# A change to a kernel

A Trainium2 kernel in raw Bass. Each change is traced through the code before it is run; then its result is given, and at the end why.

## The inputs

From the reference program:

~~~python
D_MODEL = 1024
BATCH = 1
SEQ = 512
DEPTH = 1
A_HEADS = 4
A_QK_DIM = 64
A_V_DIM = 128
A_WIDTH = A_HEADS * A_V_DIM
B_WIDTH = 512
B_CONV = 3
C_HEADDIM = 64
C_WIDTH = 512
C_HEADS = C_WIDTH // C_HEADDIM
C_GROUPS = 2
C_HPG = C_HEADS // C_GROUPS
C_STATE = 128
C_CONV = 4
C_CONV_CH = C_WIDTH + 2 * C_GROUPS * C_STATE
DT_MIN = 1e-3
DT_MAX = 1e-1
D_HEADS = 4
D_HEAD_DIM = 128
D_WIDTH = D_HEADS * D_HEAD_DIM
Q_BLOCK = 128
N_BRANCH = 4
BRANCH_WIDTH = 512
CHUNK = 64
D_FF = 2816
FFN_CONV = 3
EPS = 1e-6
NEG = -1e30
SPLITS = (A_HEADS * A_QK_DIM, A_HEADS * A_QK_DIM, A_WIDTH, A_WIDTH, A_HEADS, A_HEADS,
          B_WIDTH, B_WIDTH, B_WIDTH,
          C_WIDTH, C_CONV_CH, C_HEADS,
          D_WIDTH, D_WIDTH, D_WIDTH,
          N_BRANCH * D_MODEL)
P_IN = sum(SPLITS)
SPLIT_POINTS = tuple(int(v) for v in np.cumsum(SPLITS)[:-1])
kernel_name = 'hybrid_gated_mlstm_shortconv_ssd_stickbreak'
_drawn_inputs = setup_inputs
def setup_inputs(seed: int = 0) -> dict:
    key = jax.random.key(seed)
    ks = jax.random.split(key, 22)
    f32 = jnp.float32
    def nrm(k, shape, scale):
        return jax.random.normal(k, shape, f32) * scale
    def gain(k, shape):
        return 1.0 + 0.1 * jax.random.normal(k, shape, f32)
    dt0 = jnp.exp(jax.random.uniform(ks[9], (DEPTH, C_HEADS), f32, math.log(DT_MIN), math.log(DT_MAX)))
    return {
        'x': nrm(ks[0], (BATCH, SEQ, D_MODEL), 1.0),
        'mix_norm_g': gain(ks[1], (DEPTH, D_MODEL)),
        'w_in': nrm(ks[2], (DEPTH, D_MODEL, P_IN), D_MODEL ** -0.5),
        'a_igate_b': nrm(ks[3], (DEPTH, A_HEADS), 0.1),
        'a_fgate_b': jnp.linspace(3.0, 6.0, A_HEADS, dtype=f32)[None, :] + nrm(ks[4], (DEPTH, A_HEADS), 0.1),
        'a_norm_g': gain(ks[5], (DEPTH, A_WIDTH)),
        'b_conv_w': nrm(ks[6], (DEPTH, B_CONV, B_WIDTH), B_CONV ** -0.5),
        'c_conv_w': nrm(ks[7], (DEPTH, C_CONV, C_CONV_CH), C_CONV ** -0.5),
        'c_conv_b': nrm(ks[8], (DEPTH, C_CONV_CH), 0.02),
        'c_dt_bias': jnp.log(jnp.expm1(dt0)),
        'c_a_log': jnp.log(jax.random.uniform(ks[10], (DEPTH, C_HEADS), f32, 1.0, 16.0)),
        'c_d_skip': gain(ks[11], (DEPTH, C_HEADS)),
        'c_norm_g': gain(ks[12], (DEPTH, C_WIDTH)),
        'w_lift': nrm(ks[13], (DEPTH, N_BRANCH, BRANCH_WIDTH, D_MODEL), BRANCH_WIDTH ** -0.5),
        'w_out': nrm(ks[14], (DEPTH, D_MODEL, D_MODEL), D_MODEL ** -0.5),
        'ffn_norm_g': gain(ks[15], (DEPTH, D_MODEL)),
        'w_up': nrm(ks[16], (DEPTH, D_MODEL, 2 * D_FF), D_MODEL ** -0.5),
        'ffn_conv_w': nrm(ks[17], (DEPTH, FFN_CONV, 2 * D_FF), FFN_CONV ** -0.5),
        'ffn_conv_b': nrm(ks[18], (DEPTH, 2 * D_FF), 0.02),
        'w_down': nrm(ks[19], (DEPTH, D_FF, D_MODEL), D_FF ** -0.5),
        'final_norm_g': gain(ks[20], (D_MODEL,)),
    }
def setup_inputs(seed=0):
    import zlib
    import numpy as np
    out = dict(_drawn_inputs(seed))
    spreads = {}
    factors = {'a_igate_b': 8.0, 'c_conv_b': 5.022, 'ffn_conv_b': 4.88}
    for name, (base, spread) in spreads.items():
        noise = np.random.default_rng([zlib.crc32(name.encode()), seed]).standard_normal(out[name].shape)
        drawn = base * np.exp(spread * noise) if base else spread * noise
        out[name] = jnp.asarray(drawn.astype(out[name].dtype))
    for name, factor in factors.items():
        out[name] = (out[name] * factor).astype(out[name].dtype)
    return out
~~~

## The kernel

This version passes the check below. Parts that the changes do not touch are left out, as marked.

~~~python
from contextlib import ExitStack
import numpy as np
import concourse.bass as bass
from concourse import mybir
ALU = mybir.AluOpType
ACT = mybir.ActivationFunctionType
F32 = mybir.dt.float32
F32R = mybir.dt.float32r
P = 128
T = 512
D = 1024
KD = D // P
FF = 2816
NFF = FF // P
NB = T // P
BLK_W = [T - P * j for j in range(NB)]
BLK_O = [sum(BLK_W[:j]) for j in range(NB)]
PACK = sum(BLK_W)
EPS = 1e-6
NEG = -1e30
LINE = 512
NCOL = 4
SLICE = [(0, 256), (256, 512), (512, 1024)]
SLICE_OF = [0, 0, 1, 1, 2, 2, 2, 2]
A_HEADS, C_HEADS, D_HEADS = 4, 8, 4
A_SCALE = 64 ** -0.5
D_SCALE = 128 ** -0.5
U_DQ, U_DK, U_DV = 0, 4, 8
U_SMALL = 12
U_AQ, U_AK, U_AV, U_AO = 13, 15, 17, 21
U_XBC, U_GL_D, U_Z, U_B = 25, 33, 45, 49
U_GL_A, U_GL_B, U_GL_C = 61, 73, 85
U_OUT = 97
U_UP = U_OUT + KD
U_DOWN = U_UP + 2 * NFF
N_UNITS = U_DOWN + NFF
RING = 4
HALF = D // 2
GL = {U_GL_D: 0, U_GL_A: 1, U_GL_B: 0, U_GL_C: 1}
D_AT = [12 + 4 * h for h in range(D_HEADS)]
A_AT = [33 + 4 * h for h in range(A_HEADS)]
C_T = 52
C_AT = [C_T + 2 + 5 * (h // 2) + 2 * (h % 2) for h in range(C_HEADS)]
C_Y = [C_AT[2 * p + 1] + 2 for p in range(4)]
C_SQ = C_Y[3] + 2
V_MIX, V_FFN, V_FIN, V_AG = 0, 8, 16, 24
V_BCW, V_CCW, V_CCB, V_CNG, V_DSK = 28, 40, 72, 80, 84
V_FCW = 88
N_VEC = V_FCW + 4 * 2 * NFF
# ... lines 50 to 66 left out
def build(nc, w_stream, xT, vecs, rowsm, finrow, out_tok):
# ... lines 68 to 76 left out
    PEEL = 4
# ... lines 78 to 84 left out
    UPS = 2 * NFF - PEEL
    def gb(o):
        return (GB + X[1:] + X[:1])[bank_of[o]]
    ctx = ExitStack()
    base = 16512
    def at(name, shape, dt, offset):
        return nc.alloc_sbuf_tensor_at(name, shape, dt, offset=offset)
    class Map:
        def __init__(self, offset):
            self.at = offset
        def put(self, name, shape, dt=F32):
            size = 4 * int(np.prod(shape[1:]))
            t = at(name, shape, dt, self.at)
            self.at += (size + 31) // 32 * 32
            return t
    m = Map(base)
    raw = m.put("raw", [P, RING, 1024])
    w_hi = m.put("w_hi", [P, RING, 1024], F32R)
    w_lo = m.put("w_lo", [P, RING, 1024], F32R)
# ... lines 104 to 115 left out
    cst = m.put("cst", [P, 4])
# ... lines 117 to 171 left out
    f_si = g.put("f_si", [P, T])
    h_hi = g.put("h_hi", [P, NFF, T], F32R)
    assert g.at >= A0
    f_sq = g.put("f_sq", [P, T])
    f_ac = g.put("f_ac", [P, T])
    f_rs = g.put("f_rs", [P, T])
    H_LO = g.at
    h_lo = g.put("h_lo", [P, NFF, T], F32R)
    assert g.at <= Y1
    x1 = at("x1", [P, KD, T], F32, C0 + 5 * 4 * T)
    X1_FREE = (C0 + 5 * 4 * T - H_LO) // (4 * T)
    assert X1_FREE >= 2 and Y1 >= C0 + 13 * 4 * T
    x2 = at("x2", [P, NB, D], F32, base + 3 * RING * 4096)
    fin_bc = at("fin_bc", [P, D], F32, base + 3 * RING * 4096 + KD * 4 * T + 4 * 4 * T)
    TURN0 = 12
    x1_turned = at("x1_turned", [P, KD, T], F32, H_LO - NFF * 4 * T - 3 * 4 * T + TURN0 * 4 * T)
    assert X1_FREE <= TURN0
    xg, st = f_cv[:, 0, :, :], f_ac
    GB = [ctx.enter_context(nc.psum_tensor(f"gb{i}", [P, T], F32)) for i in range(4)]
    X = [ctx.enter_context(nc.psum_tensor(f"xb{i}", [P, T], F32)) for i in range(4)]
    DOWN_PS = X + [GB[(TILES0 + BANK0 + q) % 4] for q in range(4)]
    scr = nc.dram_tensor("scr_rows", [8, T], F32).ap()
    scr_x = nc.dram_tensor("scr_x", [T, D], F32).ap()
    scr_a = nc.dram_tensor("scr_a", [8, PACK], F32).ap()
    names = """raw0 raw1 raw2 raw3 x0 x1 x2 x3 x4 x5 x6 x7 head0_0 head1_0 head0_1 head1_1 head0_2 head1_2 head_hi head_lo vec_loaded vec_rest rsm_loaded built filled masks masks_r
        hi_ready lo_ready unit_done psum_read_dve psum_read_act act_own dve_own
        xg_hi xg_ready n1_sqr n1_acc n1_sum n1_rstd n1_xn n1_hi xn_ready
        merged_put merged_hi merged_ready
        dv_done d_scores d_masked d_soft_in d_soft d_sp_hi d_sp_lo d_suffix d_expo d_weights d_out d_hi d_lo
        g_sel g_sum g_split g_log g_rows g_en g_trans g_cols rows_out a_out
        a_nm a_en a_arg a_dec a_scores a_w a_wsum a_numden a_h a_sq a_sum a_rstd a_y a_hi a_lo
        b_hi b_lo x_tap z_made
        c_trans c_xdt c_cb c_cbm c_abc c_arg c_dec c_w c_y c_z c_sq c_acc c_sum c_rstd c_fin c_hi c_lo
        x_again x1_turned x1_out x1_back fin_loaded wo_hi wo_xg_ready wo_sq wo_acc n2_sum n2_rstd
        f_tap f_tap1 f_conv f_silu f_h f_hi f_lo o_part o_add o_sq o_gain o_rstd o_fin0 o_fin1
        out_stored""".split()
    S = {n: ctx.enter_context(nc.semaphore(n)) for n in names}
    block = ctx.enter_context(nc.Block())
    def fh(h):
        return slice(h * HALF, h * HALF + HALF)
    def gain(v, k):
        return vec[:, v + k:v + k + 1]
    def mg(k):
        return (y_hi0[:, k, :], y_lo0[:, k, :]) if k < 4 else (xn_hi[:, k, :], xn_lo[:, k, :])
    def x1g(k):
        return (xn_hi[:, k, :], xn_lo[:, k, :]) if k < 4 else (y_hi1[:, k - 4, :], y_lo1[:, k - 4, :])
    def merged_at(s):
        return {U_GL_C + 4: (0, 1), U_GL_C + 7: (2, 3), U_OUT - 1: (4, 5), U_OUT: (6, 7)}.get(s, ())
    def blk(j):
        return slice(BLK_O[j], BLK_O[j] + BLK_W[j])
    def diag(j):
        return slice(BLK_O[j], BLK_O[j] + P)
    @block.sync
    def _(sp):
        def head(u, n):
            c = slice(*SLICE[n])
            sp.dma_start(raw[:, u, c], w_stream[u][:, c]).then_inc(S[f"head{u}_{n}"], 16)
        head(0, 0)
        for k in range(KD):
            sp.dma_start(x_in[:, k, :], xT[:, k, :]).then_inc(S[f"x{k}"], 16)
            if k == 0:
                head(1, 0)
            elif k in (2, 3):
                head(0, k - 1)
                head(1, k - 1)
        for r in (2, 3):
            sp.dma_start(raw[:, r, :], w_stream[r]).then_inc(S[f"raw{r}"], 16)
        sp.dma_start(vec[:, V_BCW:], vecs[:, V_BCW:]).then_inc(S["vec_rest"], 16)
        with sp.Fori(1, N_UNITS // RING) as i:
            for r in range(RING):
                sp.wait_ge(S["lo_ready"], RING * i - RING + r + 1)
                sp.dma_start(raw[:, r, :], w_stream[RING * i + r]).then_inc(S[f"raw{r}"], 16)
        for u in range(N_UNITS // RING * RING, N_UNITS):
            sp.wait_ge(S["lo_ready"], u - RING + 1)
            sp.dma_start(raw[:, u % RING, :], w_stream[u]).then_inc(S[f"raw{u % RING}"], 16)
        for tt in range(NB):
            sp.wait_ge(S["o_fin0"], tt + 1)
            sp.dma_start(out_tok[:, tt, fh(0)], x2[:, tt, fh(0)]).then_inc(S["out_stored"], 16)
            if tt < NB - 1:
                sp.wait_ge(S["o_fin1"], tt + 1)
                sp.dma_start(out_tok[:, tt, fh(1)], x2[:, tt, fh(1)]).then_inc(S["out_stored"], 16)
        sp.wait_ge(S["out_stored"], 16 * 2 * NB)
    @block.gpsimd
    def _(pool):
        pool.memset(ones[:], 1.0).then_inc(S["built"], 1)
        pool.memset(cst[:, 0:1], 1.0).then_inc(S["built"], 1)
        pool.memset(cst[:, 1:2], EPS).then_inc(S["built"], 1)
        pool.dma_start(rsm[:], rowsm).then_inc(S["rsm_loaded"], 16)
        pool.wait_ge(S["n1_rstd"], 1)
        for k in range(KD):
            pool.tensor_tensor(x_in[:, k, :], x_in[:, k, :], stg[:, 1, :], ALU.mult).then_inc(S["n1_xn"], 1)
        pool.memset(ident[:], 0.0).then_inc(S["filled"], 1)
        pool.memset(tri[:], 1.0).then_inc(S["filled"], 1)
        pool.memset(causal[:], 1.0).then_inc(S["filled"], 1)
        pool.wait_ge(S["filled"], 3)
        pool.affine_select(out=ident[:], in_=ident[:], compare_op=ALU.not_equal, fill=1.0, base=0,
                           pattern=[[-1, P]], channel_multiplier=1).then_inc(S["masks"], 1)
        pool.affine_select(out=tri[:], in_=tri[:], compare_op=ALU.is_ge, fill=0.0, base=0,
                           pattern=[[-1, P]], channel_multiplier=1).then_inc(S["masks"], 1)
        pool.affine_select(out=causal[:], in_=causal[:], compare_op=ALU.is_ge, fill=0.0, base=0,
                           pattern=[[1, P]], channel_multiplier=-1).then_inc(S["masks"], 1)
        pool.wait_ge(S["unit_done"], U_DV)
        pool.memset(negm[:], 0.0).then_inc(S["filled"], 1)
        pool.memset(g_x[:], 0.0).then_inc(S["masks"], 1)
        pool.memset(g_row[:], 0.0).then_inc(S["masks"], 1)
        for h in range(A_HEADS):
            z0 = 64 * (1 - h % 2)
            pool.wait_ge(S["masks"], 5 + h)
            pool.memset(aq[z0:z0 + 64, h, :], 0.0).then_inc(S["masks"], 1)
        pool.wait_ge(S["masks"], 9)
        pool.wait_ge(S["filled"], 4)
        pool.affine_select(out=negm[:], in_=negm[:], compare_op=ALU.is_ge, fill=NEG, base=-1,
                           pattern=[[1, T]], channel_multiplier=-1).then_inc(S["masks"], 1)
        pool.wait_ge(S["unit_done"], U_SMALL + 1)
        pool.memset(g_one[:], 1.0).then_inc(S["masks"], 1)
        pool.wait_ge(S["g_rows"], 1)
        pool.wait_ge(S["g_en"], 1)
        pool.dma_start(scr.rearrange("(w h) t -> h w t", h=4), g_nm[:, :, :]).then_inc(S["rows_out"], 16)
        pool.dma_start(scr_a, a_run[32:40, :]).then_inc(S["a_out"], 16)
        pool.wait_ge(S["rows_out"], 16)
        pool.wait_ge(S["a_out"], 16)
        for h in range(A_HEADS):
            if h:
                pool.wait_ge(S["a_arg"], 4 * h)
            pool.dma_start(nmb[:], scr[h:h + 1, :].to_broadcast([P, T])).then_inc(S["a_nm"], 16)
            if h:
                pool.wait_ge(S["a_h"], h)
            pool.dma_start(enb[:], scr[4 + h:5 + h, :].to_broadcast([P, T])).then_inc(S["a_en"], 16)
        for h in range(C_HEADS):
            if h:
                pool.wait_ge(S["c_arg"], 4 * h)
            else:
                pool.wait_ge(S["a_y"], 2 * A_HEADS)
            pool.dma_start(abc[:], scr_a[h:h + 1, :].to_broadcast([P, PACK])).then_inc(S["c_abc"], 16)
        pool.wait_ge(S["c_lo"], 4)
        pool.dma_start(x1[:], xT).then_inc(S["x_again"], 16)
        pool.wait_ge(S["x1_out"], 16 * NB)
        pool.wait_ge(S["unit_done"], U_DOWN)
        pool.dma_start(x2[:], scr_x.rearrange("(b q) f -> q b f", b=NB)).then_inc(S["x1_back"], 16)
        pool.dma_start(fin_bc[:], finrow.to_broadcast([P, D])).then_inc(S["fin_loaded"], 16)
    @block.tensor
    def _(pe):
        def gemm(out, r, c0, rhs, ks, kk0=0, kstep=1, first=True, last_=True):
            for n, k in enumerate(ks):
                lo, hi = c0 + n * P, c0 + n * P + P
                for q, (w, x) in enumerate(((w_hi, 0), (w_hi, 1), (w_lo, 0))):
                    ins = pe.matmul(out, w[:, r, lo:hi], rhs(k)[x], start=(first and n == 0 and q == 0),
                                    stop=(last_ and n == len(ks) - 1 and q == 2))
            return ins
        def xn(k):
            return xn_hi[:, k, :], xn_lo[:, k, :]
        def xg(k):
            return y_hi[k // 4][:, k % 4, :], y_lo[k // 4][:, k % 4, :]
        def bank_free(o):
            before = [p for p in range(o) if bank_of[p] == bank_of[o]]
            if before:
                who, n = order[before[-1]]
                pe.wait_ge(S[f"psum_read_{who}"], n)
# ... lines 330 to 366 left out
                def yk(k):
                    return y_hi[s][:, k, :], y_lo[s][:, k, :]
# ... lines 369 to 384 left out
        def head(u, k, w, x, first, last_):
            return pe.matmul(GB[u][:, :], w[:, u, k * P:k * P + P], xg(k)[x], start=first, stop=last_)
        for k in range(KD):
            n = SLICE_OF[k]
            pe.wait_ge(S["xg_hi"], k + 1)
            for u in (0, 1):
                pe.wait_ge(*((S["hi_ready"], u + 1) if n == 2 else (S["head_hi"], 2 * n + u + 1)))
                head(u, k, w_hi, 0, k == 0, False)
            for u in (0, 1):
                pe.wait_ge(*((S["lo_ready"], u + 1) if n == 2 else (S["head_lo"], 2 * n + u + 1)))
                head(u, k, w_lo, 0, False, False)
            pe.wait_ge(S["xg_ready"], k + 1)
# ... lines 397 to 399 left out
        for u in range(U_OUT):
# ... lines 401 to 410 left out
            if u == 3:
# ... lines 412 to 414 left out
                pe.wait_ge(S["built"], 3)
                pe.matmul(X[0][:, :], ones[:], stg[:, 0, :], start=True, stop=True).then_inc(S["n1_sum"], 1)
                gemm(GB[u][:, :], u, 4 * P, xg, range(4, KD), first=False).then_inc(S["unit_done"], 1)
            if u == U_SMALL + 1:
                pe.wait_ge(S["g_sel"], 1)
                pe.wait_ge(S["psum_read_dve"], order[first_tile[U_SMALL]][1])
                pe.matmul(GB[3][0:96, :], sel[:], g_in[:], start=True, stop=True).then_inc(S["g_sum"], 1)
            if u == 22:
                pe.wait_ge(S["g_rows"], 1)
# ... lines 424 to 484 left out
            if u - 4 in A_AT:
# ... lines 486 to 489 left out
                else:
                    pe.wait_ge(S["a_rstd"], h)
                pe.matmul(GB[3][:, :], ones[:], t1[:, T:2 * T], start=True, stop=True).then_inc(S["a_sum"], 1)
            if u == C_T:
                pe.wait_ge(S["z_made"], 8)
# ... lines 495 to 509 left out
            if u in C_Y:
# ... lines 511 to 514 left out
                for j in range(NB):
                    for q, tt in enumerate((t0, t1)):
                        h = 2 * p + q
                        ins = pe.matmul(X[p % 2][64 * q:64 * q + 64, j * P:T], xdt[:, j, h * 64:h * 64 + 64],
                                        tt[:, blk(j)], start=(j == 0), stop=(j == NB - 1), skip_group_check=True)
                ins.then_inc(S["c_y"], 1)
            if u == C_SQ + 2:
                pe.wait_ge(S["c_acc"], 1)
                pe.wait_ge(S["a_rstd"], 4)
                pe.matmul(GB[3][:, :], ones[:], t0[:, 0:T], start=True, stop=True).then_inc(S["c_sum"], 1)
        for u in range(U_OUT, U_UP):
            pe.wait_ge(S["lo_ready"], u + 1)
# ... lines 527 to 532 left out
        for u in range(U_UP, U_UP + PEEL):
            pe.wait_ge(S["lo_ready"], u + 1)
            bank_free(first_tile[u])
            for k in range(KD):
                if u == U_UP:
                    pe.wait_ge(S["wo_xg_ready"], k + 1)
                    if k == KD - 1:
                        pe.wait_ge(S["wo_acc"], KD)
                        pe.matmul(X[0][:, :], ones[:], f_ac[:], start=True, stop=True).then_inc(S["n2_sum"], 1)
                ins = gemm(gb(first_tile[u])[:, :], u % RING, k * P, x1g, [k], first=(k == 0), last_=(k == KD - 1))
            ins.then_inc(S["unit_done"], 1)
        with pe.Fori(0, UPS // 4) as i:
            for q in range(4):
                pe.wait_ge(S["lo_ready"], U_UP + PEEL + 4 * i + q + 1)
                pe.wait_ge(S["psum_read_dve"], DVE0 - 3 + 4 * i + q)
                ins = gemm(GB[(TILES0 + BANK0 + q) % 4][:, :], (U_UP + q) % RING, 0, x1g, range(KD))
                ins.then_inc(S["unit_done"], 1)
        def down(k, tt, h, first=False, last_=False):
            for q, (x, w) in enumerate(((h_hi, w_hi), (h_hi, w_lo), (h_lo, w_hi))):
                ins = pe.matmul(DOWN_PS[2 * tt + h][:, :], x[:, k, tt * P:tt * P + P], w[:, (U_DOWN + k) % RING, fh(h)],
                                start=(first and q == 0), stop=(last_ and q == 2), skip_group_check=True)
            return ins
        BULK = NFF - RING
        for k in range(BULK):
            pe.wait_ge(S["lo_ready"], U_DOWN + k + 1)
            pe.wait_ge(S["f_lo"], k + 1)
            for tt in range(NB):
                for h in range(2):
                    if k == 0 and 2 * tt + h >= 4:
                        pe.wait_ge(S["psum_read_dve"], DVE0 + UPS - 4 + (2 * tt + h - 4) + 1)
                    ins = down(k, tt, h, first=(k == 0))
            ins.then_inc(S["unit_done"], 1)
        pe.wait_ge(S["f_lo"], NFF)
        for k in range(BULK, NFF):
            pe.wait_ge(S["lo_ready"], U_DOWN + k + 1)
            for h in range(2):
                ins = down(k, 0, h, last_=(k == NFF - 1))
                if k == NFF - 1:
                    ins.then_inc(S["o_part"], 1)
        for tt in range(1, NB):
            for h in range(2):
                for k in range(BULK, NFF):
                    ins = down(k, tt, h, last_=(k == NFF - 1))
                ins.then_inc(S["o_part"], 1)
    @block.scalar
    def _(act):
        own = [0]
        EXP_LN, SIGMOID, SILU = "natural_log_exp_and_others", "sigmoid_and_others", "silu_and_others"
        loaded = [None]
        def table(name):
            if loaded[0] != name:
                act.preload_act_table_set(name)
                loaded[0] = name
        def link(ins):
            own[0] = own[0] + 1
            ins.then_inc(S["act_own"], 1)
            act.wait_ge(S["act_own"], own[0])
        def hi(u, r, rep, n=1024):
            act.wait_ge(S[f"raw{r}"], 16 * rep + (0 if r < 2 else 16))
            act.activation(w_hi[:, r, 0:n], raw[:, r, 0:n], ACT.Copy).then_inc(S["hi_ready"], 1)
        def rstd(out, summed, n):
            table(EXP_LN)
            link(act.activation(out, summed, ACT.Ln, bias=cst[:, 1:2], scale=1.0 / n))
            return act.activation(out, out, ACT.Exp, scale=-0.5)
        act.dma_start(vec[:, 0:V_BCW], vecs[:, 0:V_BCW]).then_inc(S["vec_loaded"], 16)
        table(EXP_LN)
        def head(u, n):
            c = slice(*SLICE[n])
            act.wait_ge(S[f"head{u}_{n}"], 16)
            act.activation(w_hi[:, u, c], raw[:, u, c], ACT.Copy)\
                .then_inc(S["hi_ready" if n == 2 else "head_hi"], 1)
        def square(k):
            act.activation(sq1[:, k, :], x_in[:, k, :], ACT.Square).then_inc(S["n1_sqr"], 1)
        head(0, 0)
        act.wait_ge(S["vec_loaded"], 16)
        for k in range(KD):
            act.wait_ge(S[f"x{k}"], 16)
            act.activation(y_hi[k // 4][:, k % 4, :], x_in[:, k, :], ACT.Identity, scale=gain(V_MIX, k))\
                .then_inc(S["xg_hi"], 1)
            if k == 0:
# ... lines 613 to 621 left out
        def evac(u):
            if made[u][0] == 0:
                return
            o = first_tile[u]
            ps = gb(o)
            if U_AO <= u < U_AO + 4:
                table(SIGMOID)
                act.activation(ao[:, u - U_AO, :], ps[:, :], ACT.Sigmoid).then_inc(S["psum_read_act"], 1)
            elif U_Z <= u < U_Z + 4:
                if u == U_Z:
                    act.wait_ge(S["a_scores"], NB * A_HEADS)
                table(SILU)
                act.activation(zy[:, u - U_Z, :], ps[:, :], ACT.Silu).then_inc(S["psum_read_act"], 1)
            elif U_XBC <= u < U_XBC + 8:
                c = u - U_XBC
# ... lines 637 to 643 left out
                act.activation(stg[:, c % 2, :], ps[:, :], ACT.Identity, bias=vec[:, V_CCB + c:V_CCB + c + 1],
                               scale=vec[:, V_CCW + 4 * c + 3:V_CCW + 4 * c + 4]).then_inc(S["x_tap"], 1)
                for b in (c - 1, c) if c == 7 else (c - 1,) if c else ():
                    if b == 4:
# ... lines 648 to 650 left out
            for g in GL:
                if g <= u < g + 12 and (u - g) % 3 < 2:
# ... lines 653 to 659 left out
                    elif n >= 5:
                        act.wait_ge(S["merged_put"], 2 * (n - 5) + q + 1)
                    act.activation(gate[:, q, :], ps[:, :], ACT.Sigmoid).then_inc(S["psum_read_act"], 1)
        for u in range(U_OUT):
            act.wait_ge(S["unit_done"], u + 1)
# ... lines 665 to 669 left out
            if s - 4 in D_AT:
                h = D_AT.index(s - 4)
                table(EXP_LN)
                act.wait_ge(S["d_expo"], h + 1)
                act.activation(t1[:], t0[:], ACT.Exp).then_inc(S["d_weights"], 1)
            evac(u)
            if 2 <= u < 2 + KD // 2:
# ... lines 677 to 688 left out
            if s - 1 in D_AT:
# ... lines 690 to 695 left out
                link(act.activation(t1[:], t1[:], ACT.Exp, scale=-1.0))
                act.activation(t1[:], t1[:], ACT.Ln, bias=cst[:, 0:1]).then_inc(S["d_soft_in"], 1)
            if s - 2 in D_AT:
                h = D_AT.index(s - 2)
                act.wait_ge(S["d_soft"], h + 1)
                act.activation(sp_hi[:], t1[:], ACT.Copy).then_inc(S["d_sp_hi"], 1)
            if s == 15:
# ... lines 703 to 705 left out
                link(act.activation(g_ab[:], g_ab[:], ACT.Exp, scale=-1.0))
                act.activation(g_ab[:], g_ab[:], ACT.Ln, bias=cst[0:40, 0:1]).then_inc(S["g_log"], 1)
                act.activation(rsm[32:40, 3:4], rsm[32:40, 2:3], ACT.Exp).then_inc(S["g_log"], 1)
            if s == 20:
                table(EXP_LN)
                act.wait_ge(S["g_rows"], 1)
                act.activation(g_nm[:, 1, :], g_nm[:, 1, :], ACT.Exp).then_inc(S["g_en"], 1)
            if s in A_AT:
                h = A_AT.index(s)
                table(EXP_LN)
                act.wait_ge(S["a_arg"], 4 * (h + 1))
                act.activation(t0[:], t0[:], ACT.Exp).then_inc(S["a_dec"], 1)
            if s - 4 in A_AT:
                h = A_AT.index(s - 4)
                act.wait_ge(S["a_h"], h + 1)
                act.activation(t1[:, T:2 * T], t1[:, 0:T], ACT.Square).then_inc(S["a_sq"], 1)
            if s - 5 in A_AT:
                h = A_AT.index(s - 5)
                table(EXP_LN)
                act.wait_ge(S["a_sum"], h + 1)
                link(act.activation(t1[:, T:2 * T], GB[3][:, :], ACT.Ln,
                                    bias=cst[:, 1:2], scale=1.0 / P))
                act.activation(t1[:, T:2 * T], t1[:, T:2 * T], ACT.Exp, scale=-0.5).then_inc(S["a_rstd"], 1)
            if s - 6 in A_AT:
                h = A_AT.index(s - 6)
# ... lines 731 to 738 left out
            if s in C_AT:
# ... lines 740 to 742 left out
                act.wait_ge(S["c_arg"], 4 * (h + 1))
                act.activation(tt[:], tt[:], ACT.Exp).then_inc(S["c_dec"], 1)
            if s == C_SQ:
                act.wait_ge(S["c_y"], C_HEADS // 2)
# ... lines 747 to 762 left out
        for k in range(KD):
# ... lines 764 to 766 left out
            act.wait_ge(S["psum_read_dve"], order[first_tile[u]][1])
            act.activation(x1g(k)[0], x1[:, k, :], ACT.Identity, scale=gain(V_FFN, k)).then_inc(S["wo_hi"], 1)
            if k:
                act.wait_ge(S["wo_acc"], k)
            act.activation(f_sq[:], x1[:, k, :], ACT.Square).then_inc(S["wo_sq"], 1)
        def turn_out(b):
            act.dma_start(scr_x.rearrange("(t j) (k a i) -> a j k t i", j=32, a=4, i=32)[b],
                          x1_turned[32 * b:32 * b + 32, :, :].rearrange("j k (t i) -> j k t i", i=32))\
                .then_inc(S["x1_out"], 16)
        for q in range(PEEL):
            u = U_UP + q
            side, half = q % 2, q // 2
            if q:
                act.wait_ge(S["unit_done"], u + 1)
                hi(u + RING, u % RING, (u + RING) // RING)
            else:
                table(EXP_LN)
                act.wait_ge(S["n2_sum"], 1)
# ... lines 785 to 788 left out
            act.wait_ge(S["psum_read_dve"], order[first_tile[u]][1])
            act.activation(f_cv[:, half, side, :], f_sq[:], ACT.Identity, bias=fcw[:, q, 3:4],
                           scale=fcw[:, q, 2:3]).then_inc(S["f_tap"], 1)
            if side == 1:
                act.wait_ge(S["f_conv"], q)
                act.activation(f_si[:], f_cv[:, half, 0, :], ACT.Silu).then_inc(S["f_silu"], 1)
                act.wait_ge(S["f_h"], half + 1)
                act.activation(h_hi[:, half, :], f_cv[:, half, 1, :], ACT.Copy).then_inc(S["f_hi"], 1)
            act.wait_ge(S["x1_turned"], KD)
            turn_out(q)
        def hi_loop(u, r, i, n=1024):
            act.wait_ge(S["unit_done"], u + 1)
            hi(0, r, i, n)
        with act.Fori(0, UPS // 4) as i:
            for q in range(4):
                side, half = q % 2, q // 2
                hi_loop(U_UP + PEEL + 4 * i + q, (U_UP + q) % RING, (U_UP + PEEL + q + RING) // RING + i)
                tile, pair = PEEL + 4 * i + q, PEEL // 2 + 2 * i + half
                act.wait_ge(S["psum_read_dve"], DVE0 + 4 * i + q + 1)
                act.activation(f_cv[:, half, side, :], f_sq[:], ACT.Identity,
                               bias=fcw[:, tile, 3:4], scale=fcw[:, tile, 2:3]).then_inc(S["f_tap"], 1)
                if side == 1:
                    act.wait_ge(S["f_conv"], tile)
                    act.activation(f_si[:], f_cv[:, half, 0, :], ACT.Silu).then_inc(S["f_silu"], 1)
                    act.wait_ge(S["f_h"], pair + 1)
                    act.activation(h_hi[:, pair, :], f_cv[:, half, 1, :], ACT.Copy).then_inc(S["f_hi"], 1)
        for u in range(U_DOWN, N_UNITS - RING):
            act.wait_ge(S["unit_done"], u + 1)
            hi(u + RING, u % RING, (u + RING) // RING)
        table(EXP_LN)
        for tt in range(NB):
            for h in range(2):
                act.wait_ge(S["o_add"], 2 * tt + h + 1)
                act.activation(f_sq[:], x2[:, tt, fh(h)], ACT.Square, accum_out=st[:, 4 * tt + h:4 * tt + h + 1])\
                    .then_inc(S["o_sq"], 1)
                act.wait_ge(S["o_sq"], 2 * tt + h + 1)
                if h == 0:
                    link(act.activation(st[:, 4 * tt + 2:4 * tt + 3], st[:, 4 * tt:4 * tt + 1], ACT.Identity,
                                        bias=cst[:, 1:2], scale=1.0 / D))
            link(act.activation(st[:, 4 * tt + 3:4 * tt + 4], st[:, 4 * tt + 1:4 * tt + 2], ACT.Ln,
                                bias=st[:, 4 * tt + 2:4 * tt + 3], scale=1.0 / D))
            act.activation(st[:, 4 * tt + 3:4 * tt + 4], st[:, 4 * tt + 3:4 * tt + 4], ACT.Exp, scale=-0.5)\
                .then_inc(S["o_rstd"], 1)
            act.wait_ge(S["o_rstd"], tt + 1)
            act.wait_ge(S["o_gain"], tt + 1)
            act.activation(x2[:, tt, fh(1)], xg[:, tt % 2, :], ACT.Identity, scale=st[:, 4 * tt + 3:4 * tt + 4])\
                .then_inc(S["o_fin1"], 1)
        act.wait_ge(S["o_fin1"], NB)
        act.dma_start(out_tok[:, NB - 1, fh(1)], x2[:, NB - 1, fh(1)]).then_inc(S["out_stored"], 16)
    @block.vector
    def _(dve):
        own = [0]
        def link(ins):
            own[0] = own[0] + 1
            ins.then_inc(S["dve_own"], 1)
            dve.wait_ge(S["dve_own"], own[0])
        def lo(u, r, n=1024):
            dve.wait_ge(S["hi_ready"], u + 1)
            dve.tensor_tensor(w_lo[:, r, 0:n], raw[:, r, 0:n], w_hi[:, r, 0:n].bitcast(F32), ALU.subtract)\
                .then_inc(S["lo_ready"], 1)
        def small_gain(u, r):
            dve.wait_ge(S["hi_ready"], u + 1)
            dve.tensor_tensor(w_small[:], raw[:, r, :].rearrange("p (k c) -> p k c", k=KD)[:, :, 0:P // NCOL],
                              vec[:, V_MIX:V_MIX + KD].unsqueeze(2).to_broadcast([P, KD, P // NCOL]), ALU.mult)\
                .then_inc(S["lo_ready"], 1)
        def split_lo(out, x, high):
            return dve.tensor_tensor(out, x, high.bitcast(F32), ALU.subtract)
        def split_gain(out, x, v, k, high):
            return dve.scalar_tensor_tensor(out=out, in0=x, scalar=gain(v, k), in1=high.bitcast(F32),
                                            op0=ALU.mult, op1=ALU.subtract)
        def head(u, n):
            c = slice(*SLICE[n])
            dve.wait_ge(*((S["hi_ready"], u + 1) if n == 2 else (S["head_hi"], 2 * n + u + 1)))
            dve.tensor_tensor(w_lo[:, u, c], raw[:, u, c], w_hi[:, u, c].bitcast(F32), ALU.subtract)\
                .then_inc(S["lo_ready" if n == 2 else "head_lo"], 1)
        head(0, 0)
        head(1, 0)
# ... lines 866 to 882 left out
        def evac(u):
            n = made[u][0]
            if n == 0:
                return
            o = first_tile[u]
            ps = gb(o)
            def read(ins):
                ins.then_inc(S["psum_read_dve"], 1)
            if u < U_DK:
                if u == 0:
                    dve.wait_ge(S["n1_rstd"], 1)
                read(dve.scalar_tensor_tensor(out=dq[:, u, :], in0=ps[:, :], scalar=D_SCALE, in1=stg[:, 1, :],
                                              op0=ALU.mult, op1=ALU.mult))
            elif u < U_DV:
                read(dve.tensor_tensor(dk[:, u - U_DK, :], ps[:, :], stg[:, 1, :], ALU.mult))
            elif u < U_DV + 4:
                for tb in range(NB):
# ... lines 900 to 955 left out
            for g in GL:
                if g <= u < g + 12 and (u - g) % 3 == 2:
                    b = list(GL).index(g)
                    t = (u - g) // 3
                    for q in range(2):
# ... lines 961 to 967 left out
                        else:
                            dve.tensor_tensor(gt, ps[:, :], gt, ALU.mult).then_inc(S["psum_read_dve"], 1)
                            dve.wait_ge(S["psum_read_dve"], order[o + q][1])
                            if b >= 2:
# ... lines 972 to 1186 left out
        for k in range(KD):
# ... lines 1188 to 1194 left out
            dve.wait_ge(S["wo_sq"], k + 1)
            dve.tensor_tensor(f_ac[:], f_ac[:], f_sq[:], ALU.add).then_inc(S["wo_acc"], 1)
            dve.wait_ge(S["wo_acc"], k + 1)
            lo(u + RING, u % RING)
            dve.transpose(x1_turned[:, k, :], x1[:, k, :]).then_inc(S["x1_turned"], 1)
        for q in range(PEEL):
# ... lines 1201 to 1203 left out
            if q == 0:
                dve.wait_ge(S["n2_rstd"], 1)
            else:
                dve.wait_ge(S["f_conv"], q)
            dve.tensor_tensor(f_sq[:], gb(first_tile[u])[:, :], f_rs[:], ALU.mult).then_inc(S["psum_read_dve"], 1)
            dve.wait_ge(S["psum_read_dve"], order[first_tile[u]][1])
            dve.wait_ge(S["f_tap"], q + 1)
            w = f_cv[:, half, side, :]
            dve.scalar_tensor_tensor(out=w[:, 1:T], in0=f_sq[:, 0:T - 1], scalar=fcw[:, q, 1:2],
                                     in1=w[:, 1:T], op0=ALU.mult, op1=ALU.add).then_inc(S["f_tap1"], 1)
            dve.wait_ge(S["f_tap1"], q + 1)
            dve.scalar_tensor_tensor(out=w[:, 2:T], in0=f_sq[:, 0:T - 2], scalar=fcw[:, q, 0:1],
                                     in1=w[:, 2:T], op0=ALU.mult, op1=ALU.add).then_inc(S["f_conv"], 1)
            if side == 1:
# ... lines 1218 to 1220 left out
                dve.wait_ge(S["f_hi"], half + 1)
                split_lo(h_lo[:, half, :], w, h_hi[:, half, :]).then_inc(S["f_lo"], 1)
        def up(i, q):
            side, half = q % 2, q // 2
            tile, pair = PEEL + 4 * i + q, PEEL // 2 + 2 * i + half
            w, ps = f_cv[:, half, side, :], GB[(TILES0 + BANK0 + q) % 4]
            dve.wait_ge(S["unit_done"], U_UP + PEEL + 4 * i + q + 1)
            dve.wait_ge(S["f_conv"], tile)
            dve.tensor_tensor(f_sq[:], ps[:, :], f_rs[:], ALU.mult).then_inc(S["psum_read_dve"], 1)
            lo(U_UP + PEEL + RING + 4 * i + q, (U_UP + q) % RING)
            dve.wait_ge(S["f_tap"], tile + 1)
            dve.scalar_tensor_tensor(out=w[:, 1:T], in0=f_sq[:, 0:T - 1], scalar=fcw[:, tile, 1:2],
                                     in1=w[:, 1:T], op0=ALU.mult, op1=ALU.add).then_inc(S["f_tap1"], 1)
            dve.wait_ge(S["f_tap1"], tile + 1)
            dve.scalar_tensor_tensor(out=w[:, 2:T], in0=f_sq[:, 0:T - 2], scalar=fcw[:, tile, 0:1],
                                     in1=w[:, 2:T], op0=ALU.mult, op1=ALU.add).then_inc(S["f_conv"], 1)
            if side == 1:
                dve.wait_ge(S["f_conv"], tile + 1)
                dve.wait_ge(S["f_silu"], pair + 1)
                dve.tensor_tensor(w, w, f_si[:], ALU.mult).then_inc(S["f_h"], 1)
                dve.wait_ge(S["f_hi"], pair + 1)
                split_lo(h_lo[:, pair, :], w, h_hi[:, pair, :]).then_inc(S["f_lo"], 1)
        EARLY = (X1_FREE - PEEL // 2) // 2
        with dve.Fori(0, EARLY) as i:
            for q in range(4):
                up(i, q)
        dve.wait_ge(S["x1_out"], 16 * NB)
        with dve.Fori(EARLY, UPS // 4) as i:
            for q in range(4):
                up(i, q)
        for u in range(U_DOWN, N_UNITS - RING):
            lo(u + RING, u % RING)
        dve.wait_ge(S["x1_back"], 16)
        dve.wait_ge(S["fin_loaded"], 16)
        for tt in range(NB):
            for h in range(2):
                dve.wait_ge(S["o_part"], 2 * tt + h + 1)
                dve.tensor_tensor(x2[:, tt, fh(h)], DOWN_PS[2 * tt + h][:, :], x2[:, tt, fh(h)], ALU.add)\
                    .then_inc(S["o_add"], 1)
            dve.wait_ge(S["o_add"], 2 * tt + 2)
            if tt >= 2:
                dve.wait_ge(S["o_fin1"], tt - 1)
            dve.tensor_tensor(xg[:, tt % 2, :], x2[:, tt, fh(1)], fin_bc[:, fh(1)], ALU.mult).then_inc(S["o_gain"], 1)
            dve.wait_ge(S["o_rstd"], tt + 1)
            dve.scalar_tensor_tensor(out=x2[:, tt, fh(0)], in0=x2[:, tt, fh(0)], scalar=st[:, 4 * tt + 3:4 * tt + 4],
                                     in1=fin_bc[:, fh(0)], op0=ALU.mult, op1=ALU.mult).then_inc(S["o_fin0"], 1)
    ctx.close()
def lay_out(inputs):
    f = {k: np.asarray(v) for k, v in inputs.items()}
    w_in = f["w_in"][0]
    def slabs(w):
        k, n = w.shape
        return np.ascontiguousarray(w.reshape(k // P, P, n).transpose(1, 0, 2)).reshape(P, -1)
    c = np.cumsum([0, 256, 256, 512, 512, 4, 4, 512, 512, 512, 512, 1024, 8, 512, 512, 512, 4096])
    (aq, ak, av, ao, ai, af, bb, bc, bx, cz, cx, cdt, sq, sk, sv, gt) = [w_in[:, c[n]:c[n + 1]] for n in range(16)]
    stream = np.zeros((N_UNITS, P, 1024), np.float32)
    def put(u, w, width=P):
        for n in range(w.shape[1] // width):
            stream[u + n] = slabs(w[:, n * width:(n + 1) * width])
    def put_tokens(u, w):
        for n in range(2):
            s = slabs(w[:, 256 * n:256 * n + 256])
            stream[u + 2 * n], stream[u + 2 * n + 1] = s[:, :1024], s[:, 1024:]
    put(U_DQ, sq); put(U_DK, sk);
    for n in range(4):
        stream[U_DV + n] = slabs(sv[256 * n:256 * n + 256])
    small = np.zeros((D, P), np.float32)
    small[:, 0:4], small[:, 4:8], small[:, 8:16] = ai, af, cdt
    stream[U_SMALL] = slabs(small)
    put(U_AQ, aq); put(U_AK, ak); put_tokens(U_AV, av); put(U_AO, ao)
    put(U_Z, cz); put(U_XBC, cx)
    for n in range(4):
        for q, w in enumerate((bc, bx, bb)):
            stream[U_B + 3 * n + q] = slabs(w[:, n * P:n * P + P])
    lift = f["w_lift"][0]
# ... lines 1296 to 1302 left out
    up = f["w_up"][0]
    for t in range(NFF):
        for q in range(2):
            stream[U_UP + 2 * t + q] = slabs(up[:, FF * q + P * t:FF * q + P * t + P])
    stream[U_DOWN:] = f["w_down"][0].reshape(NFF, P, D)
    def cols(v):
        v = v.reshape(-1, v.shape[-1] // P, P)
        return v.transpose(2, 1, 0)
    vec = np.zeros((P, N_VEC), np.float32)
    vec[:, V_MIX:V_MIX + 8] = cols(f["mix_norm_g"])[:, :, 0]
    vec[:, V_FFN:V_FFN + 8] = cols(f["ffn_norm_g"])[:, :, 0]
    vec[:, V_FIN:V_FIN + 8] = cols(f["final_norm_g"])[:, :, 0]
    vec[:, V_AG:V_AG + 4] = cols(f["a_norm_g"])[:, :, 0]
    vec[:, V_BCW:V_BCW + 12] = cols(f["b_conv_w"][0]).reshape(P, 12)
    vec[:, V_CCW:V_CCW + 32] = cols(f["c_conv_w"][0]).reshape(P, 32)
    vec[:, V_CCB:V_CCB + 8] = cols(f["c_conv_b"])[:, :, 0]
    vec[:, V_CNG:V_CNG + 4] = cols(f["c_norm_g"])[:, :, 0]
    vec[:, V_DSK:V_DSK + 4] = cols(np.repeat(f["c_d_skip"], 64, axis=1))[:, :, 0]
    fc = np.zeros((P, NFF, 2, 4), np.float32)
    fc[:, :, :, 0:3] = cols(f["ffn_conv_w"][0]).reshape(P, 2, NFF, 3).transpose(0, 2, 1, 3)
    fc[:, :, :, 3] = cols(f["ffn_conv_b"]).reshape(P, 2, NFF).transpose(0, 2, 1)
    vec[:, V_FCW:] = fc.reshape(P, -1)
    rows = np.zeros((40, 4), np.float32)
# ... lines 1326 to 1332 left out
def kernel(**inputs):
    import concourse.bacc as bacc
    from concourse.bass_utils import run_bass_kernel_spmd
    nc = bacc.Bacc("TRN2", target_bir_lowering=False, num_devices=1)
    arrays = lay_out(inputs)
    aps = [nc.dram_tensor(n, a.shape, mybir.dt.from_np(a.dtype), kind="ExternalInput").ap()
           for n, a in arrays.items()]
    out = nc.dram_tensor("out_tok", (P, NB, D), F32, kind="ExternalOutput").ap()
    build(nc, *aps, out)
    r = run_bass_kernel_spmd(nc, [arrays], core_ids=[0])
    got = r.results[0]["out_tok"]
    return np.ascontiguousarray(got.transpose(1, 0, 2)).reshape(1, T, D)
~~~

## The check

Each version is built for the chip and then run in the instruction-level simulator with its race detector on. The run must end, and the outputs must be finite and agree with the reference within bounds. A version can fail by a data race, a semaphore race, a deadlock, NaN or inf, wrong values, a read of memory that it has not written, or a refusal by the build. The simulator fills memory that was never written with NaN and refuses most reads of bytes that still belong to an earlier tile.

## Change 1, to the kernel above

~~~diff
--- before.py
+++ after.py
@@ -207,6 +207,8 @@
         out_stored""".split()
     S = {n: ctx.enter_context(nc.semaphore(n)) for n in names}
     block = ctx.enter_context(nc.Block())
+    def piece(n):
+        return slice(256 * n, 256 * n + 256)
     def fh(h):
         return slice(h * HALF, h * HALF + HALF)
     def gain(v, k):
@@ -244,13 +246,15 @@
         for u in range(N_UNITS // RING * RING, N_UNITS):
             sp.wait_ge(S["lo_ready"], u - RING + 1)
             sp.dma_start(raw[:, u % RING, :], w_stream[u]).then_inc(S[f"raw{u % RING}"], 16)
-        for tt in range(NB):
+        for tt in range(NB - 1):
             sp.wait_ge(S["o_fin0"], tt + 1)
             sp.dma_start(out_tok[:, tt, fh(0)], x2[:, tt, fh(0)]).then_inc(S["out_stored"], 16)
-            if tt < NB - 1:
-                sp.wait_ge(S["o_fin1"], tt + 1)
-                sp.dma_start(out_tok[:, tt, fh(1)], x2[:, tt, fh(1)]).then_inc(S["out_stored"], 16)
-        sp.wait_ge(S["out_stored"], 16 * 2 * NB)
+            sp.wait_ge(S["o_fin1"], tt + 1)
+            sp.dma_start(out_tok[:, tt, fh(1)], x2[:, tt, fh(1)]).then_inc(S["out_stored"], 16)
+        for n in range(2):
+            sp.wait_ge(S["o_fin0"], NB + n)
+            sp.dma_start(out_tok[:, NB - 1, piece(n)], x2[:, NB - 1, piece(n)]).then_inc(S["out_stored"], 16)
+        sp.wait_ge(S["out_stored"], 16 * (2 * (NB - 1) + 4))
     @block.gpsimd
     def _(pool):
         pool.memset(ones[:], 1.0).then_inc(S["built"], 1)
@@ -571,9 +575,19 @@
                     ins.then_inc(S["o_part"], 1)
         for tt in range(1, NB):
             for h in range(2):
+                if (tt, h) == (NB - 1, 1):
+                    continue
                 for k in range(BULK, NFF):
                     ins = down(k, tt, h, last_=(k == NFF - 1))
                 ins.then_inc(S["o_part"], 1)
+        pe.wait_ge(S["o_add"], 2)
+        for c in range(2):
+            for k in range(BULK, NFF):
+                for q, (x, w) in enumerate(((h_hi, w_hi), (h_hi, w_lo), (h_lo, w_hi))):
+                    ins = pe.matmul(DOWN_PS[c][:, 0:256], x[:, k, (NB - 1) * P:T],
+                                    w[:, (U_DOWN + k) % RING, piece(2 + c)], start=(k == BULK and q == 0),
+                                    stop=(k == NFF - 1 and q == 2), skip_group_check=True)
+            ins.then_inc(S["o_part"], 1)
     @block.scalar
     def _(act):
         own = [0]
@@ -816,7 +830,7 @@
             act.wait_ge(S["unit_done"], u + 1)
             hi(u + RING, u % RING, (u + RING) // RING)
         table(EXP_LN)
-        for tt in range(NB):
+        for tt in range(NB - 1):
             for h in range(2):
                 act.wait_ge(S["o_add"], 2 * tt + h + 1)
                 act.activation(f_sq[:], x2[:, tt, fh(h)], ACT.Square, accum_out=st[:, 4 * tt + h:4 * tt + h + 1])\
@@ -833,8 +847,25 @@
             act.wait_ge(S["o_gain"], tt + 1)
             act.activation(x2[:, tt, fh(1)], xg[:, tt % 2, :], ACT.Identity, scale=st[:, 4 * tt + 3:4 * tt + 4])\
                 .then_inc(S["o_fin1"], 1)
-        act.wait_ge(S["o_fin1"], NB)
-        act.dma_start(out_tok[:, NB - 1, fh(1)], x2[:, NB - 1, fh(1)]).then_inc(S["out_stored"], 16)
+        lc = 4 * (NB - 1)
+        for n, cols in enumerate((fh(0), piece(2), piece(3))):
+            m = 2 * (NB - 1) + n + 1
+            act.wait_ge(S["o_add"], m)
+            act.activation(f_sq[:, 0:cols.stop - cols.start], x2[:, NB - 1, cols], ACT.Square,
+                           accum_out=st[:, lc + n:lc + n + 1]).then_inc(S["o_sq"], 1)
+            act.wait_ge(S["o_sq"], m)
+            bias = cst[:, 1:2] if n == 0 else st[:, lc + 3 + n:lc + 4 + n]
+            link(act.activation(st[:, lc + 4 + n:lc + 5 + n], st[:, lc + n:lc + n + 1],
+                                ACT.Ln if n == 2 else ACT.Identity, bias=bias, scale=1.0 / D))
+        act.activation(st[:, lc + 3:lc + 4], st[:, lc + 6:lc + 7], ACT.Exp, scale=-0.5).then_inc(S["o_rstd"], 1)
+        act.wait_ge(S["o_rstd"], NB)
+        act.wait_ge(S["o_gain"], NB + 1)
+        for n in (3, 2):
+            act.activation(x2[:, NB - 1, piece(n)], xg[:, (NB - 1) % 2, 256 * (n - 2):256 * (n - 2) + 256], ACT.Identity,
+                           scale=st[:, lc + 3:lc + 4]).then_inc(S["o_fin1"], 1)
+        for n in (3, 2):
+            act.wait_ge(S["o_fin1"], NB + 3 - n)
+            act.dma_start(out_tok[:, NB - 1, piece(n)], x2[:, NB - 1, piece(n)]).then_inc(S["out_stored"], 16)
     @block.vector
     def _(dve):
         own = [0]
@@ -1252,7 +1283,7 @@
             lo(u + RING, u % RING)
         dve.wait_ge(S["x1_back"], 16)
         dve.wait_ge(S["fin_loaded"], 16)
-        for tt in range(NB):
+        for tt in range(NB - 1):
             for h in range(2):
                 dve.wait_ge(S["o_part"], 2 * tt + h + 1)
                 dve.tensor_tensor(x2[:, tt, fh(h)], DOWN_PS[2 * tt + h][:, :], x2[:, tt, fh(h)], ALU.add)\
@@ -1264,6 +1295,22 @@
             dve.wait_ge(S["o_rstd"], tt + 1)
             dve.scalar_tensor_tensor(out=x2[:, tt, fh(0)], in0=x2[:, tt, fh(0)], scalar=st[:, 4 * tt + 3:4 * tt + 4],
                                      in1=fin_bc[:, fh(0)], op0=ALU.mult, op1=ALU.mult).then_inc(S["o_fin0"], 1)
+        tt = NB - 1
+        dve.wait_ge(S["o_fin1"], tt - 1)
+        link(dve.tensor_tensor(x2[:, tt, fh(1)], DOWN_PS[2 * tt + 1][:, :], x2[:, tt, fh(1)], ALU.add))
+        for n, cols in enumerate((fh(0), piece(2), piece(3))):
+            m = 2 * tt + n + 1
+            dve.wait_ge(S["o_part"], m)
+            ps = (DOWN_PS[2 * tt][:, :], DOWN_PS[0][:, 0:256], DOWN_PS[1][:, 0:256])[n]
+            dve.tensor_tensor(x2[:, tt, cols], ps, x2[:, tt, cols], ALU.add).then_inc(S["o_add"], 1)
+            if n:
+                dve.wait_ge(S["o_add"], m)
+                dve.tensor_tensor(xg[:, tt % 2, 256 * (n - 1):256 * n], x2[:, tt, cols], fin_bc[:, cols], ALU.mult)\
+                    .then_inc(S["o_gain"], 1)
+        dve.wait_ge(S["o_rstd"], tt + 1)
+        for n in range(2):
+            dve.scalar_tensor_tensor(out=x2[:, tt, piece(n)], in0=x2[:, tt, piece(n)], scalar=st[:, 4 * tt + 3:4 * tt + 4],
+                                     in1=fin_bc[:, piece(n)], op0=ALU.mult, op1=ALU.mult).then_inc(S["o_fin0"], 1)
     ctx.close()
 def lay_out(inputs):
     f = {k: np.asarray(v) for k, v in inputs.items()}
~~~

### Trace

1. Hunks in order.
 - `piece(n)` is a 256-column slice.
 - SP tail: blocks 0..2 keep two stores each; block 3 gets `piece(0)` and `piece(1)` on `o_fin0`; the final `out_stored` target becomes 16*(6+4).
 - PE: (tt,h)=(3,1) skips its last four k; after `o_add` 2 those k go to `DOWN_PS[0]` and `DOWN_PS[1]`, columns 0:256.
 - ACT: loop to tt=2, then three squares, three linked sums in `st`, an Exp, two scalings into `x2`, two stores.
 - DVE: loop to tt=2, then a linked add from `DOWN_PS[7]`, three adds, two gain products into `xg`, two scalings.

2. Column coverage. `piece(0)`, `piece(1)` are 0:256 and 256:512, which is `fh(0)`. `piece(2)`, `piece(3)` are 512:768 and 768:1024, which is `fh(1)`. SP stores 0 and 1, ACT stores 3 and 2, so row block 3 is stored exactly once.

3. Sum over k for block 3, second half. The bulk loop still runs `down(k, 3, 1)` for k=0..17 (NFF=22, RING=4), starting at k=0, into `DOWN_PS[7]`. The new loops cover k=18..21 with the same three products. The moving operand is `w[:, (U_DOWN + k) % RING, piece(2 + c)]`, the stationary is tokens 384:512, and the output is [128, 256]. All 22 k are counted once, in fp32.

4. Does `start=True` in the borrowed banks destroy a live sum? `DOWN_PS[0]` and `[1]` are X[0] and X[1], two banks. Their sums for tt=0 are read by the DVE adds that give `o_add` 1 and 2, and PE does `pe.wait_ge(S["o_add"], 2)`. The Trainium skill says a first matmul clears the bits of its whole bank; each bank here holds one group of one piece, started only at k=18, q=0. The later 11 matmuls accumulate. No other group lives there.

5. Is `DOWN_PS[7]` finished when DVE reads it without its own `o_part` wait? DVE has passed `o_part` >= 6 in the tt=2 trip. Every `o_part` increment sits on a matmul issued after the bulk loop, and the Trainium skill states that matmuls complete in program order. So the k=17 write has landed. Nothing on PE writes bank 7 afterwards because of the `continue`. Meanwhile PE may be writing `DOWN_PS[6]`, X[0] or X[1], which are other banks, so no bank collision arises.

6. That group in bank 7 never gets a `stop`. Does the read suffer? `down` carries `skip_group_check=True`, and the skill gives the last flag no observable effect and permits a synchronised read of a partial sum. The stored data is the k=0..17 sum.

7. `o_part` by count: tt=0 gives 1,2; tt=1 gives 3,4; tt=2 gives 5,6; (3,0) gives 7; c=0 gives 8; c=1 gives 9. DVE waits m=7,8,9 for n=0,1,2 and reads `DOWN_PS[6]`, `[0][:, 0:256]`, `[1][:, 0:256]`. Matching.

8. DVE in-place chain. The linked add writes `x2[:, 3, 512:1024]` and waits on `dve_own`, so the n=1 and n=2 adds see landed values. n=0 touches 0:512 only. After n=1, `dve.wait_ge(S["o_add"], 8)` precedes the product that reads piece 2; after n=2 the wait is 9. `link` is not used inside the printed `up` loop bodies, so its Python count holds here. Each add has one PSUM input and one SBUF input, which is legal.

9. `xg[:, 1]` reuse. Its previous reader is the ACT scaling of tt=1, giving `o_fin1` 2. DVE waits `o_fin1` >= tt-1 = 2 before anything in the tail. Piece 2 is put at 0:256 (n=1) and piece 3 at 256:512 (n=2). ACT reads `256 * (n - 2)`: n=3 gives 256:512, n=2 gives 0:256. The halves correspond.

10. ACT sums, lc=12. n=0: accumulator in st[12]; Identity writes st[16] = s0/D + EPS. n=1: st[13]; bias st[16]; writes st[17]. n=2: st[14]; bias st[17]; Ln writes st[18]. Exp reads st[18] and writes st[15]. Each accumulator is awaited by `o_sq` 7, 8, 9 (six from the loop), each Identity and Ln result passes through `link`, and the Exp result is awaited by `o_rstd` 4. The skill warns that an accumulator or scale read on the same engine is stale without a semaphore; here each has one. Slices 12..18 do not touch 8..11 of tt=2 and fit the 512 columns of `f_ac`. The Ln and Exp share the active set, and the printed code already uses Identity and Square under it.

11. `f_sq` is rewritten at widths 512, 256, 256, each after the previous square's `o_sq` wait. ACT waits `o_add` 7, 8, 9 before reading halves and pieces of `x2`; DVE produces exactly those numbers in that order.

12. Overwrites of `x2` block 3. ACT writes pieces 3 and 2 after `o_rstd` 4 and `o_gain` 5. `o_gain` is 3 from the loop plus 2, so both DVE product reads are complete; ACT's own square reads are complete by `o_sq` 9. DVE writes pieces 0 and 1 after `o_rstd` 4, which follows ACT's square of `fh(0)`, and its own `o_add` 9 covers the earlier write. The DVE scalar st[15] is `4 * tt + 3` with tt=3, written by the Exp that gives `o_rstd` 4.

13. Stores. `o_fin1`: 3 from the loop, then 4 for piece 3 and 5 for piece 2. ACT waits `NB + 3 - n`, that is 4 then 5, before the matching DMA. `o_fin0`: 3, then 4 for piece 0 and 5 for piece 1; SP waits 4 and 5. `out_stored`: SP issues 6+2, ACT 2, total 160, and the only wait is at 160, so no partial value is met by a mixture of DMAs.

14. Could the new PE wait close a cycle? `o_add` 2 needs `o_part` 2, `x1_back` and `fin_loaded`. `x1_back` needs `unit_done` >= U_DOWN and `x1_out`, both before PE's tail. DVE's `o_fin1` 2 needs ACT's tt=1 work, which needs `o_add` 4 and `o_gain` 2, already issued by DVE. PE pieces need nothing later, so every chain runs forward.

15. Weight slots: PE has passed `lo_ready` for k=18..21, and no unit follows to refill the ring, so the late reads of `w_hi` and `w_lo` stay valid.

16. Weighing. Every counter agrees, columns map correctly, and no uninitialised byte is read. The riskiest new access is the DVE read of the unstopped `DOWN_PS[7]`, together with reuse of X[0] and X[1]; the first is closed by the earlier `dve.wait_ge(S["o_part"], 2 * tt + h + 1)` and in-order matmuls, the second by `pe.wait_ge(S["o_add"], 2)`. The forecast is a pass, with a small reserve for a builder or simulator check on the open group.

Verdict before the run: it passes the check (chance of passing: 90 in 100).

### Result

The version passed the check. It also gave the right result on a Trainium2 chip.

## Why change 1 passed

A near version failed with a data race:

~~~text
PsumBankConflict: PSUM bank conflict (core 0): DVE READ(gb2) and the earlier PE WRITE(gb2) both use PSUM bank 2, partitions 0-31, and nothing orders them: the earlier instruction is PE instruction #4422 and engine DVE is only synchronized with PE instructions through #4410.
Prior Instruction I-4280 :  PE Matmult out=[dt.float32@gb2_set+256:[[512, 128], [1, 256]]] in=[dt.float32r@w_hi_50_set+2816:[[4096, 128], [1, 256]], dt.float32r@h_lo_110_set+11136:[[11264, 128], [1, 128]]] start_tensor_calc=False stop_tensor_calc=True tile_size=(128, 128) tile_position=(0, 0)  update:S[o_part]++1
[cut]
~~~

From that version to this one:

~~~diff
--- before.py
+++ after.py
@@ -581,10 +581,11 @@
                     ins = down(k, tt, h, last_=(k == NFF - 1))
                 ins.then_inc(S["o_part"], 1)
+        pe.wait_ge(S["o_add"], 2)
         for c in range(2):
             for k in range(BULK, NFF):
                 for q, (x, w) in enumerate(((h_hi, w_hi), (h_hi, w_lo), (h_lo, w_hi))):
-                    ins = pe.matmul(DOWN_PS[2 * NB - 1][:, 256 * c:256 * c + 256],
-                                    x[:, k, (NB - 1) * P:T], w[:, (U_DOWN + k) % RING, piece(2 + c)],
-                                    start=False, stop=(c == 1 and k == NFF - 1 and q == 2), skip_group_check=True)
+                    ins = pe.matmul(DOWN_PS[c][:, 0:256], x[:, k, (NB - 1) * P:T],
+                                    w[:, (U_DOWN + k) % RING, piece(2 + c)], start=(k == BULK and q == 0),
+                                    stop=(k == NFF - 1 and q == 2), skip_group_check=True)
             ins.then_inc(S["o_part"], 1)
     @block.scalar
@@ -1297,9 +1298,10 @@
         tt = NB - 1
         dve.wait_ge(S["o_fin1"], tt - 1)
+        link(dve.tensor_tensor(x2[:, tt, fh(1)], DOWN_PS[2 * tt + 1][:, :], x2[:, tt, fh(1)], ALU.add))
         for n, cols in enumerate((fh(0), piece(2), piece(3))):
             m = 2 * tt + n + 1
             dve.wait_ge(S["o_part"], m)
-            dve.tensor_tensor(x2[:, tt, cols], DOWN_PS[2 * tt + (n > 0)][:, cols.start % HALF:cols.start % HALF + cols.stop - cols.start],
-                              x2[:, tt, cols], ALU.add).then_inc(S["o_add"], 1)
+            ps = (DOWN_PS[2 * tt][:, :], DOWN_PS[0][:, 0:256], DOWN_PS[1][:, 0:256])[n]
+            dve.tensor_tensor(x2[:, tt, cols], ps, x2[:, tt, cols], ALU.add).then_inc(S["o_add"], 1)
             if n:
                 dve.wait_ge(S["o_add"], m)
~~~

The change hands over the last output half in two pieces so that DVE can add piece 2 while PE still computes piece 3. The danger is that both pieces lie in one PSUM bank.

The near version did that: both went to `DOWN_PS[2 * NB - 1][:, 256 * c:256 * c + 256]`. The message names a PE write at `gb2_set+256` (`[1, 256]`), the second piece, with `update:S[o_part]++1`, against a DVE read of gb2. DVE was ordered through #4410 and the write is #4422. The gap of 12 is one piece, 4 k times 3 products, so the read is likely the piece 2 add after `o_part` 8. The columns are disjoint, but the Trainium skill's PSUM page says disjoint columns of one bank and quadrant still collide; the message enforces the same rule.

Here `DOWN_PS[c][:, 0:256]` puts the pieces in X[0] and X[1]. Reading X[0] overlaps only writes to X[1]. `pe.wait_ge(S["o_add"], 2)` orders the tt=0 reads of both banks before their reuse. The bulk sum stays in `DOWN_PS[7]`, which PE no longer writes: its k=0..17 writes precede `o_part` 6, which DVE has passed. The linked add folds that sum in before the piece adds, and `start=(k == BULK and q == 0)` begins each piece afresh.

The trace in hindsight. The forecast was right. Steps 4 and 5 decided it: separate banks for the two pieces, `o_add` 2 before reuse, and a bulk bank that PE has left. Recounting gives `o_part` 7, 8, 9, `o_gain` 5, `o_fin1` 4 and 5, and `out_stored` 160, as written. 

The pass settles the doubt of steps 6 and 16 about reading a group that never gets a stop: neither the build nor the simulator refused it, and the separate chip run gave the right result. The `link` count in step 8 was checked only against printed loop bodies.

To carry over. When a PSUM result is split so that one engine reads the first piece while PE writes the next, check that the pieces lie in different banks or at least in different quadrants (disjoint columns are not enough), and that each borrowed bank's earlier reader is awaited first.
